# A change to a kernel

A Trainium2 kernel in Tile for eight cores. Each change is traced through the code before it is run; then its result is given, and at the end why.

## The inputs

From the reference program:

~~~python
D_MODEL = 1024
BATCH = 1
SEQ = 1024
DEPTH = 1
N_BRANCH = 4
MIX = D_MODEL // 4
ML_HEADS = 4
ML_DH = MIX // ML_HEADS
ML_CHUNK = 64
GLA_HEADS = 4
GLA_DH = MIX // GLA_HEADS
GLA_RANK = 16
GLA_TAU = 16.0
GLA_CHUNK = 16
CONF_WIDTH = 31
SC_WIDTH = 3
FFN_WIDTH = 3
FFN_HIDDEN = ((8 * D_MODEL // 3 + 255) // 256) * 256
EPS = 1e-6
IN_SPLITS = (
    ("ml_q", MIX), ("ml_k", MIX), ("ml_v", MIX), ("ml_o", MIX),
    ("ml_i", ML_HEADS), ("ml_f", ML_HEADS),
    ("gla_q", MIX), ("gla_k", MIX), ("gla_v", MIX), ("gla_r", MIX), ("gla_a", GLA_RANK),
    ("conf", 2 * MIX),
    ("sc", 3 * MIX),
    ("gate", N_BRANCH * D_MODEL),
)
IN_WIDTH = sum(w for _, w in IN_SPLITS)
kernel_name = "hybrid_gated_mlstm_gla_conformer_shortconv_block"
_drawn_inputs = setup_float32
def setup_float32(seed: int = 0) -> dict:
    key = jax.random.key(0)
    keys = list(jax.random.split(key, 40))
    def nrm(shape, scale):
        return jax.random.normal(keys.pop(), shape, jnp.float32) * scale
    L = DEPTH
    D = D_MODEL
    return {
        "x": nrm((BATCH, SEQ, D), 1.0),
        "c": nrm((BATCH, D), 1.0),
        "ada_w": nrm((L, D, 6 * D), 0.5 * D ** -0.5),
        "ada_b": nrm((L, 6 * D), 0.02),
        "tm_pre_g": 1.0 + nrm((L, D), 0.05),
        "tm_post_g": 1.0 + nrm((L, D), 0.05),
        "cm_pre_g": 1.0 + nrm((L, D), 0.05),
        "cm_post_g": 1.0 + nrm((L, D), 0.05),
        "w_in": nrm((L, D, IN_WIDTH), D ** -0.5),
        "ml_i_bias": nrm((L, ML_HEADS), 0.1),
        "ml_f_bias": 3.0 + nrm((L, ML_HEADS), 0.5),
        "ml_norm_g": 1.0 + nrm((L, MIX), 0.05),
        "w_ml_out": nrm((L, MIX, D), MIX ** -0.5),
        "gla_w_a2": nrm((L, GLA_RANK, MIX), GLA_RANK ** -0.5),
        "gla_a_bias": nrm((L, MIX), 0.1),
        "gla_norm_g": 1.0 + nrm((L, MIX), 0.05),
        "w_gla_out": nrm((L, MIX, D), MIX ** -0.5),
        "conf_dw_w": nrm((L, CONF_WIDTH, MIX), CONF_WIDTH ** -0.5),
        "conf_dw_b": nrm((L, MIX), 0.02),
        "conf_ln_g": 1.0 + nrm((L, MIX), 0.05),
        "conf_ln_b": nrm((L, MIX), 0.02),
        "w_conf_out": nrm((L, MIX, D), MIX ** -0.5),
        "conf_out_b": nrm((L, D), 0.02),
        "sc_dw_w": nrm((L, SC_WIDTH, MIX), SC_WIDTH ** -0.5),
        "w_sc_out": nrm((L, MIX, D), MIX ** -0.5),
        "merge_gate_b": nrm((L, N_BRANCH * D), 0.02),
        "w_o": nrm((L, D, D), D ** -0.5),
        "ffn_w_up": nrm((L, D, 2 * FFN_HIDDEN), D ** -0.5),
        "ffn_dw_w": nrm((L, FFN_WIDTH, 2 * FFN_HIDDEN), FFN_WIDTH ** -0.5),
        "ffn_w_down": nrm((L, FFN_HIDDEN, D), FFN_HIDDEN ** -0.5),
    }
def setup_float32(seed=0):
    import zlib
    import numpy as np
    out = dict(_drawn_inputs(seed))
    spreads = {}
    factors = {'tm_post_g': 3.828,
     'cm_pre_g': 2.903,
     'cm_post_g': 3.894,
     'ml_i_bias': 64.0,
     'ml_norm_g': 8.0,
     'gla_a_bias': 8.0,
     'gla_norm_g': 8.0,
     'conf_dw_b': 8.0,
     'conf_ln_g': 8.0,
     'conf_ln_b': 40.845,
     'conf_out_b': 29.215,
     'merge_gate_b': 8.0}
    for name, (base, spread) in spreads.items():
        noise = np.random.default_rng([zlib.crc32(name.encode()), seed]).standard_normal(out[name].shape)
        drawn = base * np.exp(spread * noise) if base else spread * noise
        out[name] = __import__('jax').numpy.asarray(drawn.astype(out[name].dtype))
    for name, factor in factors.items():
        out[name] = (out[name] * factor).astype(out[name].dtype)
    return out
def setup_inputs():
    return {k: jnp.asarray(v).astype(jnp.bfloat16) for k, v in setup_float32(0).items()}
~~~

## The kernel

This version passes the check below. Parts that the changes do not touch are left out, as marked.

~~~python
import numpy as np
import ml_dtypes
import concourse.bass as bass
import concourse.tile as tile
from concourse import mybir
from concourse import replica_groups as rgm
from concourse.libnrt import PhysicalAddress
BF = mybir.dt.bfloat16
F = mybir.dt.float32
I16 = mybir.dt.int16
A = mybir.ActivationFunctionType
O = mybir.AluOpType
X = mybir.AxisListType.X
ds = bass.ds
G8 = [list(range(8))]
EPS = 1e-6
NEG = -1e30
HW = 352
def input_shard_spec():
    return {
        "x": (None, ("core_a", "core_b", "hbm"), None),
        "c": (None, ("core_a", "core_b", "hbm")),
        "ada_w": (None, ("core_a", "core_b", "hbm"), None),
    }
def _consts():
    bf = ml_dtypes.bfloat16
    s = np.arange(128)[:, None]
    t = np.arange(128)[None, :]
    cb = np.zeros((128, 3, 128), np.float32)
    cb[:, 0] = np.eye(128)
# ... lines 31 to 45 left out
def kernel(tc, ins, outs):
    nc = tc.nc
    V, S, P, T = nc.vector, nc.scalar, nc.gpsimd, nc.tensor
# ... lines 49 to 54 left out
    with tc.sbuf_pool(name="sb", bufs=1) as sb, tc.psum_pool(name="ps", bufs=1) as ps:
        def psum(shape, dt, tag, bufs, name):
            return ps.tile(shape, dt, tag=tag, bufs=bufs, name=name)
        def mm(shape, name, dt=F):
            return psum(shape, dt, "mm", 4, name)
        def sm(shape, name, dt=F):
            return psum(shape, dt, "sm", 4, name)
        def t_(shape, dt, name, **k):
            return sb.tile(shape, dt, name=name, **k)
        live = []
        cap_now = [3.3]
        def ld(out, in_, cost=0.0, q=None, cap=None):
            cap = cap or cap_now[0]
            d = (q or nc.sync).dma_start(out=out, in_=in_)
            if cost:
                tot = 0.0
                for prev, c_ in reversed(live):
                    tot += c_
                    if tot >= cap:
                        tc.add_manual_dep(d.ins, prev.ins.name,
                                          mybir.DependencyInfo(mybir.DependencyClass.Sync, mybir.DependencyReason.DATA),
                                          reason="bounded DMA backlog")
                        break
                live.append((d, cost))
            return d
        def v128(name):
            return ins[name][0, :].rearrange("(r c) -> r c", c=128)
        c_sb = t_([128, 1], BF, "c_sb")
        ada_d = ins["ada_w"][0, :, :]
        ada_t = t_([128, 2048], BF, "ada_t")
        cb = t_([128, 3, 128], BF, "cb")
        R0 = t_([64, 128], BF, "R0")
        w_in = ins["w_in"][0, :, :].rearrange("(k p) c -> p k c", p=128)
        w1 = [t_([128, 8, 128], BF, f"w1_{j}") for j in range(3)]
        wg = [t_([128, 8, 128], BF, f"wg{b}") for b in range(4)]
        x_own = t_([128, 1024], BF, "x_own")
        ld(c_sb[:], ins["c"][0, :].rearrange("(p o) -> p o", o=1))
        for i in range(2):
            ld(x_own[:, 512 * i:512 * i + 512], ins["x"][0, :, 512 * i:512 * i + 512], 0.4)
        ld(ada_t[:], ada_d[:, 0:2048], 1.6)
        pid = nc.sync.partition_id()
        offs = [pid * 128, pid * 128 + 1032, pid * 128 + 2072 + (pid // 4) * 256]
        wsm = t_([128, 8, 80], BF, "wsm")
        R1 = t_([68, 128], BF, "R1")
        R3 = t_([64, 128], BF, "R3")
        warm_in = t_([128, 512], BF, "warm_in")
        R2 = t_([32, 128], BF, "R2")
        ifb = t_([36, 2], BF, "ifb")
        for z in (wsm, R3, ifb):
            P.memset(z[:], 0.0)
        wa2 = t_([16, 256], BF, "wa2")
        cf = t_([4, 644], F, "cf")
        mk = t_([128, 128], I16, "mk")
        co = t_([128, 32], F, "co")
        cob = t_([128, 1024], BF, "cob")
        ada_r = t_([128, 4096], BF, "ada_r", tag="w_up_s")
        ident, ones, negm = cb[:, 0, :], cb[:, 1, :], cb[:, 2, :]
        ndexp, ones4, d4 = cf[:, 0:512], cf[:, 512:640], cf[:, 640:644]
        oneh, ngm, nj0 = co[:, 0:8], co[:, 8:16], co[:, 16:24]
        def load_w1(j):
            for k in (0, 4):
                ld(w1[j][:, k:k + 4], w_in[:, k:k + 4, ds(offs[j], 128)], 0.75)
        def load_wg(b):
            for k in (0, 4):
                ld(wg[b][:, k:k + 4], w_in[:, k:k + 4, ds(pid * 128 + 3352 + 1024 * b, 128)], 0.75)
        ld(cb[:], cb_d[:, :, :], 0.3)
        ld(R0[0:8, :], v128("tm_pre_g"))
        ld(R0[8:56, :], v128("ada_b"))
        def row(r0, n, src):
            ld(R3[r0:r0 + n, :], src)
        ld(wsm[:, :, 0:8], w_in[:, :, 1024:1032], 0.45)
        ld(wsm[:, :, 64:80], w_in[:, :, 2056:2072], 0.45)
        load_w1(0)
        ld(R1[0:6, :], ins["sc_dw_w"][0, :, :].rearrange("k (r c) -> (k r) c", c=128))
        ld(R1[6:68, :], ins["conf_dw_w"][0, :, :].rearrange("k (r c) -> (k r) c", c=128))
        load_w1(1)
        ld(ifb[0:4, 0:1], ins["ml_i_bias"][0, :].rearrange("(p o) -> p o", o=1))
        ld(ifb[32:36, 1:2], ins["ml_f_bias"][0, :].rearrange("(p o) -> p o", o=1))
        ld(wa2[:], ins["gla_w_a2"][0, :, :])
        row(36, 2, v128("gla_a_bias"))
        row(32, 2, v128("ml_norm_g"))
        row(34, 2, v128("gla_norm_g"))
        row(38, 2, v128("conf_dw_b"))
        row(40, 2, v128("conf_ln_g"))
        row(42, 2, v128("conf_ln_b"))
        row(44, 4, ins["merge_gate_b"][0, :].rearrange("(b d) -> b d", b=4)[:, ds(pid * 128, 128)])
        load_w1(2)
        ld(cf[:], cf_d[:, :])
        ld(co[:], co_d[ds(pid, 1), :].to_broadcast([128, 32]))
        load_wg(3)
        ld(mk[:], mk_d[:, :])
        row(8, 8, v128("tm_post_g"))
        row(16, 8, v128("cm_pre_g"))
        row(24, 8, v128("cm_post_g"))
        load_wg(2)
        on1 = t_([128, 128], F, "on1")
        epsh = t_([128, 8], F, "epsh")
        epsc = t_([128, 1], F, "epsc")
        cbias = t_([128, 2], F, "cbias")
        nz = t_([4, 128], F, "nz")
        qzm = t_([128, 2, 2, 128], BF, "qzm")
        qzg = t_([128, 2, 2, 128], BF, "qzg")
        vaug = t_([128, 4, 65], BF, "vaug")
        ATg = t_([128, 4, 128], BF, "ATg")
        pay = t_([128, 140], F, "pay")
        sA = t_([128, 8, 128], BF, "sA")
        sB = t_([128, 8, 128], BF, "sB")
        sC = t_([128, 8, 160], BF, "sC")
        rA = t_([128, 8, 128], BF, "rA")
        rB = t_([128, 8, 128], BF, "rB")
        rC = t_([128, 8, 160], BF, "rC")
        V.memset(warm_in[:], 0.0)
        V.memset(epsc[:], EPS)
        keep = tc.keep_in_program_order
        keep(S.preload_act_table_set("natural_log_exp_and_others"))
        def a2a(dst, src, pat="R p S f -> S p R f"):
            with tc.collective(replica_groups=G8, shared_outs=[dst], sems=1) as cc:
                inc = cc.remote_dma_broadcast_einops(dst, src, remote_sem=cc.sems[0], rearrange=pat)
                cc.wait_inc(cc.sems[0], inc, acquire=[dst])
        def ag(dst, src):
            with tc.collective(replica_groups=G8, shared_outs=[dst], sems=1) as cc:
                inc = cc.remote_dma_broadcast_einops(dst, src, remote_sem=cc.sems[0], repeat="R p f -> S p R f")
                cc.wait_inc(cc.sems[0], inc, acquire=[dst])
        ET = mybir.EngineType
        with tc.manual_schedule(engines={ET.PE, ET.Activation, ET.DVE, ET.Pool}):
            ce = t_([128, 4], F, "ce")
            S.activation(ce[:, 0:1], c_sb[:], A.Exp, scale=-1.0)
            V.tensor_scalar(out=ce[:, 1:2], in0=ce[:, 0:1], scalar1=1.0, scalar2=None, op0=O.add)
            V.reciprocal(ce[:, 2:3], ce[:, 1:2])
            cs = t_([128, 1], BF, "cs")
            V.tensor_tensor(out=cs[:], in0=ce[:, 2:3], in1=c_sb[:], op=O.mult)
            G1 = t_([128, 8], F, "G1")
            ssq = t_([128, 4], F, "ssq")
            rs = t_([128, 2], F, "rs")
            jk = t_([128, 1024], BF, "jk", tag="gs1")
            xs = t_([128, 1024], BF, "xs", tag="gs0")
            xn = [t_([128, 4, 128], BF, f"xn{i}", tag=f"gs{2 + i}") for i in range(2)]
            hT = t_([128, 4, 8, 2, 128], BF, "hT", tag="bigB0")
            pw = mm([128, 512], "warm")
            for i in range(7):
                T.matmul(pw[:], warm_in[:, 0:128], warm_in[:], start=True, stop=True)
            S.activation(jk[:, 0:512], x_own[:, 0:512], A.Square, accum_out=ssq[:, 0:1])
            V.scalar_tensor_tensor(out=jk[:, 512:1024], in0=x_own[:, 512:1024], scalar=1.0, in1=x_own[:, 512:1024],
                                   op0=O.mult, op1=O.mult, accum_out=ssq[:, 1:2])
            V.tensor_scalar(out=ssq[:, 2:3], in0=ssq[:, 1:2], scalar1=1.0 / 1024, scalar2=EPS, op0=O.mult, op1=O.add)
            S.activation(rs[:, 0:1], ssq[:, 0:1], A.Ln, scale=1.0 / 1024, bias=ssq[:, 2:3])
            S.activation(rs[:, 1:2], rs[:, 0:1], A.Exp, scale=-0.5)
            for i in range(2):
                V.tensor_scalar(out=xs[:, 512 * i:512 * i + 512], in0=x_own[:, 512 * i:512 * i + 512], scalar1=rs[:, 1:2], scalar2=None, op0=O.mult)
            def mod_mm(w, n, name):
                pm = sm([128, 32], "pm" + name)
                for i in range(n):
                    T.matmul(pm[:, i:i + 1], w[:, 128 * i:128 * i + 128], cs[:], start=True, stop=True)
                mine = t_([128, n], F, "mm" + name)
                V.tensor_copy(mine[:], pm[:, 0:n])
                ev = t_([128, 8, n], F, "me" + name)
                res = t_([128, n], F, "mr" + name)
                def fin(bias):
                    V.tensor_reduce(out=res[:], in_=ev[:].rearrange("p r i -> p i r"), axis=X, op=O.add)
                    V.tensor_tensor(out=res[:], in0=res[:], in1=bias, op=O.add)
                return res, ev, mine, fin
            mod_t, ev_t, mine_t, fin_t = mod_mm(ada_t, 16, "t")
            def to_cols(R, n, name):
                v = t_([128, n], F, name)
                pv = sm([128, n], "pv", BF)
                T.transpose(pv[:], R[0:n, :], ident[0:n, 0:n])
                V.tensor_copy(v[:], pv[:])
                return v
            SH1 = mod_t[:, 0:8]
            cw = t_([128, 68], BF, "cw")
            xTo = t_([128, 8, 128], BF, "xTo")
            xsq = t_([128, 8, 128], BF, "xsq", tag="wsq")
            hTo = t_([128, 8, 128], BF, "hTo")
            px = [mm([128, 4, 128], "px", BF) for _ in range(2)]
            for k in range(8):
                T.transpose(px[k // 4][:, k % 4, :], xs[:, 128 * k:128 * k + 128], ident)
            V.tensor_copy(xn[0][:], px[0][:])
            S.activation(xn[1][:], px[1][:], A.Copy)
            dsts = [hT[:, c].rearrange("p s k t -> p s (k t)") for c in range(4)]
            with tc.collective(replica_groups=G8, shared_outs=[ev_t[:]] + dsts, sems=5) as cc:
                incs = [cc.remote_dma_broadcast_einops(ev_t[:], mine_t[:], remote_sem=cc.sems[4], repeat="R p f -> S p R f")]
                for c in range(4):
                    src = xn[c // 2][:, 2 * (c % 2):2 * (c % 2) + 2].rearrange("p k t -> p (k t)")
                    incs.append(cc.remote_dma_broadcast_einops(dsts[c], src, remote_sem=cc.sems[c], repeat="R p f -> S p R f"))
                cc.wait_inc(cc.sems[4], incs[0], acquire=[ev_t[:]])
                for c in range(4):
                    cc.wait_inc(cc.sems[c], incs[c + 1], acquire=[dsts[c]])
            v0 = to_cols(R0, 56, "v0")
            pxo = sm([128, 8, 128], "pxo", BF)
            for k in range(8):
                T.transpose(pxo[:, k, :], x_own[:, 128 * k:128 * k + 128], ident)
            S.activation(xTo[:], pxo[:], A.Copy)
            S.activation(xsq[:], xTo[:], A.Square)
            V.memset(R2[:], 0.0)
            V.memset(cob[:], 0.0)
            V.memset(on1[:], 1.0)
            V.memset(epsh[:], -0.5)
            V.memset(cbias[:, 0:1], EPS)
            V.memset(cbias[:, 1:2], float(np.log(0.5)))
            V.memset(nz[:], 0.0)
            for q in (qzm, qzg):
                V.memset(q[64:128, :, 0, :], 0.0)
                V.memset(q[0:64, :, 1, :], 0.0)
            V.memset(vaug[:, :, 64:65], 1.0)
            V.memset(ATg[:], 0.0)
            V.memset(pay[:, 139:140], 0.0)
            V.memset(sC[:, 0, 0:32], 0.0)
            V.tensor_copy(wsm[:, :, 32:36], wsm[:, :, 4:8])
            pvw = sm([128, 68], "pvw", BF)
            T.transpose(pvw[:], R1[:], ident[0:68, 0:68])
            V.tensor_copy(cw[:, 0:6], pvw[:, 0:6])
            V.tensor_scalar(out=cw[:, 6:68], in0=pvw[:, 6:68], scalar1=0.5, scalar2=None, op0=O.mult)
            pxx = sm([128, 128], "pxx")
            for k in range(8):
                T.matmul(pxx[:], ones, xsq[:, k, :], start=k == 0, stop=k == 7)
            sxx = t_([128, 128], F, "sxx")
            S.activation(sxx[:], pxx[:], A.Copy)
            pw = sm([128, 512], "warm")
            for i in range(4):
                T.matmul(pw[:], ident, warm_in[:], start=True, stop=True)
            fin_t(v0[:, 8:24])
            V.scalar_tensor_tensor(out=G1[:], in0=mod_t[:, 8:16], scalar=1.0, in1=v0[:, 0:8], op0=O.add, op1=O.mult)
            for k in range(8):
                if k < 4:
                    V.tensor_scalar(out=hTo[:, k, :], in0=xn[0][:, k, :], scalar1=G1[:, k:k + 1], scalar2=SH1[:, k:k + 1], op0=O.mult, op1=O.add)
                else:
                    S.activation(hTo[:, k, :], xn[1][:, k - 4, :], A.Identity, scale=G1[:, k:k + 1], bias=SH1[:, k:k + 1])
            def modulate(k):
                o = hT[:, k // 2, :, k % 2, :]
                V.tensor_scalar(out=o, in0=o, scalar1=G1[:, k:k + 1], scalar2=SH1[:, k:k + 1], op0=O.mult, op1=O.add)
            wbg = t_([128, 8, 256], BF, "wbg", tag="ada_t")
            ld(wbg[:], w_in[:, :, 2584:2840], 1.6)
            hv = t_([128, 16], F, "hv")
            dg = t_([128, 68, 128], BF, "dg", tag="bigD")
            def diag(eng, i0):
                eng.tensor_tensor(out=dg[:, i0:i0 + 4, :], in0=ident.unsqueeze(1).to_broadcast([128, 4, 128]),
                                  in1=cw[:, i0:i0 + 4].unsqueeze(2).to_broadcast([128, 4, 128]), op=O.mult)
            for i0 in range(0, 32, 4):
                diag(P, i0)
            cap_now[0] = 1.5
            for q in range(4):
                ld(ada_r[:, 1024 * q:1024 * q + 1024], ada_d[:, 2048 + 1024 * q:3072 + 1024 * q], 0.8)
            load_wg(1)
            load_wg(0)
            ld(cob[0:1, :], ins["conf_out_b"][:, :])
            wouts = []
            xa = [t_([128, 4, 1024], BF, f"w_b{h}", tag=f"bigA{h}") for h in range(2)]
            for i, nm in enumerate(("w_sc_out", "w_conf_out", "w_gla_out", "w_ml_out")):
                w = xa[i // 2][:, 2 * (i % 2):2 * (i % 2) + 2, :]
                for k in range(2):
                    ld(w[:, k], ins[nm][0, 128 * k:128 * k + 128, :], 0.8)
                wouts.append(w)
            w_sc, w_conf, w_gla, w_ml = wouts
            w_o = t_([128, 8, 1024], BF, "w_o_s")
            for k in range(8):
                ld(w_o[:, k], ins["w_o"][0, 128 * k:128 * k + 128, :], 0.8)
                if k < 6:
                    g, j = k // 3, k % 3
                    n = 128 if j < 2 else 96
                    ld(R2[9 * g + 3 * j:9 * g + 3 * j + 3, 0:n], ins["ffn_dw_w"][0, :, :][:, ds(pid * HW + 2816 * g + 128 * j, n)])
            dn_d = ins["ffn_w_down"][0, :, :].rearrange("(s r) d -> r s d", r=HW)
            w_dn = []
            def load_dn(j, tag):
                r0, r1 = ((0, 128), (128, 256), (256, 352))[j]
                w = t_([128, 8, 1024], BF, f"w_dn{j}", tag=tag)
                for s4 in range(8):
                    ld(w[0:r1 - r0, s4], dn_d[r0:r1, s4, :], 0.8)
                w_dn.append(w)
            def proj(w, h, name, k0=0, k1=8, p_=None):
                p_ = p_ or mm([128, 512], name)
                for kt in range(k0, k1):
                    T.matmul(toks(p_), w[:, kt, :], hT[:, kt // 2, 4 * h:4 * h + 4, kt % 2, :], start=kt == 0, stop=kt == 7)
                return p_
            def toks(p_):
                return p_[:].rearrange("p (s t) -> p s t", s=4)
            gs = [t_([128, 8, 128], BF, f"gs{i}") for i in range(4)]
            gr = [t_([128, 8, 128], BF, f"gr{i}") for i in range(4)]
            def gate(b, h):
                return proj(wg[b], h, "p2")
            def gate_fin(b, h, p2):
                S.activation(gs[b][:, 4 * h:4 * h + 4, :], toks(p2), A.Tanh, scale=0.5, bias=hv[:, b:b + 1])
            def a2a_many(pairs):
                with tc.collective(replica_groups=G8, shared_outs=[d[:] for d, _, _ in pairs], sems=len(pairs)) as cc:
                    incs = []
                    for i, (d, s_, kind) in enumerate(pairs):
                        kw = {"rearrange": "R p S f -> S p R f"} if kind else {"repeat": "R p f -> S p R f"}
                        incs.append(cc.remote_dma_broadcast_einops(d[:], s_[:], remote_sem=cc.sems[i], **kw))
                    for i, (d, _, _) in enumerate(pairs):
                        cc.wait_inc(cc.sems[i], incs[i], acquire=[d[:]])
            prow = sm([128, 128], "prow")
            for kt in range(8):
                T.matmul(prow[0:80, :], wsm[:, kt, :], hTo[:, kt, :], start=kt == 0, stop=kt == 7)
            rows = t_([4, 9, 128], F, "rows", tag="prod")
            ifb32 = t_([36, 2], F, "ifb32")
            V.tensor_copy(ifb32[:], ifb[:])
            pi, pf = prow[0:4, :], prow[32:36, :]
            ab, mn, ee, ll, lf, bl, zz, cm, ml_ = [rows[:, i, :] for i in range(9)]
            a_sb = t_([16, 128], BF, "a_sb")
            pAB = [mm([128, 512], "p1") for _ in range(4)]
            def ab_step(k0, k1):
                for kt in range(k0, k1):
                    modulate(kt)
                    for i in range(4):
                        proj(w1[i // 2], i % 2, "p1", kt, kt + 1, pAB[i])
            ab_step(0, 2)
            V.tensor_scalar(out=mn, in0=pf, scalar1=ifb32[32:36, 1:2], scalar2=0.0, op0=O.add, op1=O.min)
            V.tensor_copy(a_sb[:], prow[64:80, :])
            S.activation(ab, pf, A.Abs, bias=ifb32[32:36, 1:2])
            S.activation(ee, ab, A.Exp, scale=-1.0)
            S.activation(ll, ee, A.Ln, bias=1.0)
            ab_step(2, 4)
            v1 = to_cols(R3, 48, "v1")
            V.tensor_scalar(out=hv[:, 0:4], in0=v1[:, 44:48], scalar1=0.5, scalar2=None, op0=O.mult)
            V.tensor_scalar(out=hv[:, 4:8], in0=v1[:, 32:36], scalar1=0.5, scalar2=None, op0=O.mult)
            V.tensor_scalar(out=hv[:, 8:12], in0=v1[:, 40:44], scalar1=0.5, scalar2=None, op0=O.mult)
            pla = sm([128, 2, 128], "pla")
            for i in range(2):
                T.matmul(pla[:, i, :], wa2[:, 128 * i:128 * i + 128], a_sb[:], start=True, stop=True)
            ab_step(4, 6)
            V.tensor_tensor(out=lf, in0=mn, in1=ll, op=O.subtract)
            V.tensor_tensor_scan(bl, ones4[:, 0:128], lf, 0.0, O.mult, O.add)
            V.scalar_tensor_tensor(out=zz, in0=pi, scalar=ifb32[0:4, 0:1], in1=bl, op0=O.add, op1=O.subtract)
            V.tensor_tensor_scan(cm, nz[:], zz, -3e38, O.add, O.max)
            la = t_([128, 5, 2, 128], F, "la")
            for i in range(2):
                S.activation(la[:, 0, i, :], pla[:, i, :], A.Abs, bias=v1[:, 36 + i:37 + i])
            S.activation(la[:, 2], la[:, 0], A.Exp, scale=-1.0)
            S.activation(la[:, 3], la[:, 2], A.Ln, bias=1.0)
            for i in range(2):
                V.tensor_scalar(out=la[:, 1, i, :], in0=pla[:, i, :], scalar1=v1[:, 36 + i:37 + i], scalar2=0.0, op0=O.add, op1=O.min)
            V.tensor_tensor(out=ml_, in0=bl, in1=cm, op=O.add)
            ab_step(6, 8)
            for i, s_ in ((0, sA), (2, sB)):
                V.tensor_copy(s_[:, 0:4, :], toks(pAB[i]))
                S.activation(s_[:, 4:8, :], toks(pAB[i + 1]), A.Copy)
            a2a_many([(rA, sA, 1), (rB, sB, 1)])
            for i0 in range(32, 44, 4):
                diag(P, i0)
            sc4 = t_([4, 16], F, "sc4")
            V.tensor_scalar(out=sc4[:, 8:12], in0=d4, scalar1=cm[:, 127:128], scalar2=-1.0, op0=O.mult, op1=O.mult)
            V.tensor_scalar(out=sc4[:, 0:4], in0=d4, scalar1=ml_[:, 127:128], scalar2=None, op0=O.mult)
            V.tensor_scalar(out=sc4[:, 4:8], in0=d4, scalar1=bl[:, 127:128], scalar2=None, op0=O.mult)
            V.tensor_tensor(out=la[:, 4], in0=la[:, 1], in1=la[:, 3], op=O.subtract)
            bg = t_([128, 2, 128], F, "bgc")
            for i in range(2):
                V.tensor_tensor_scan(bg[:, i, :], on1[:], la[:, 4, i, :], 0.0, O.mult, O.add)
            pE = sm([128, 4, 128], "pE")
            T.matmul(pE[:], ident, negm.unsqueeze(1).to_broadcast([128, 4, 128]), start=True, stop=False)
            for h in range(4):
                T.matmul(pE[:, h, :], ndexp[:, 128 * h:128 * h + 128], cm, start=False, stop=h == 3)
            pS = sm([128, 24], "pS")
            T.matmul(pS[:, 12:16], zz, d4, start=True, stop=True)
            T.matmul(pS[:, 0:12], ones4[:, 0:128], sc4[:, 0:12], start=True, stop=True)
            p20 = proj(w1[2], 0, "p1")
            bg4 = bg[:].rearrange("p a (i s) -> p a i s", i=4)
            D3 = t_([128, 2, 320], F, "D3", tag="hx")
# ... lines 411 to 414 left out
            def decay(i):
                n = 32 * (i + 1)
                V.tensor_tensor(out=D3[:, :, o3[i]:o3[i] + n], in0=bg[:, :, n - 1:n].to_broadcast([128, 2, n]), in1=bg[:, :, 0:n], op=O.subtract)
# ... lines 418 to 424 left out
            PW = t_([128, 4, 128], BF, "PW")
# ... lines 426 to 428 left out
            S.activation(sC[:, 1:5, 0:32], toks(p20)[:, :, 96:128], A.Copy)
            V.tensor_scalar(out=qzm[0:64, :, 0, :], in0=rA[0:64, 0:2, :], scalar1=0.125, scalar2=None, op0=O.mult)
            V.tensor_scalar(out=qzm[64:128, :, 1, :], in0=rA[64:128, 0:2, :], scalar1=0.125, scalar2=None, op0=O.mult)
            pT = sm([128, 4, 128], "pT", BF)
            for i in range(4):
                T.transpose(pT[:, i, :], rA[:, 2 + i, :], ident)
            p21 = proj(w1[2], 1, "p1")
            ktm = t_([128, 256], BF, "ktm")
            vtg = t_([128, 256], BF, "vtg")
# ... lines 438 to 440 left out
            V.tensor_tensor(out=vw[:], in0=vaug[:], in1=wst[:].unsqueeze(2).to_broadcast([128, 4, 65]), op=O.mult)
            V.tensor_scalar(out=pay[:, 137:139], in0=bg[:, :, 127:128].rearrange("p a o -> p (a o)"), scalar1=1.0 / 16, scalar2=None, op0=O.mult)
            EqI = t_([128, 2, 128], BF, "EqI")
            D1 = t_([128, 2, 4, 32], F, "D1")
# ... lines 445 to 463 left out
            for a in range(2):
                T.matmul(pSt[:, a, :], ktm[:, 128 * a:128 * a + 128], vw[:, 2 * a:2 * a + 2, :], start=True, stop=True)
            V.tensor_copy(pm_[0:64], pSt[0:64, :, 0:65])
            V.tensor_copy(pm_[64:128], pSt[64:128, :, 65:130])
            pTg = sm([128, 4, 128], "pTg", BF)
            for i in range(2):
                T.transpose(pTg[:, i, :], rB[:, 4 + i, :], ident)
            for a in range(2):
                T.transpose(pTg[:, 2 + a, :], kB[:, a, 192:320], ident)
            kdt = t_([128, 2, 128], BF, "kdt")
            V.tensor_copy(kdt[:], pTg[:, 2:4, :])
# ... lines 475 to 477 left out
            for a in range(2):
                T.matmul(pSg[:, a, :], kdt[:, a, :], vtg[:, 128 * a:128 * a + 128], start=True, stop=True)
            V.tensor_copy(pg_[0:64], pSg[0:64, :, 0:64])
            S.activation(pg_[64:128], pSg[64:128, :, 64:128], A.Copy)
# ... lines 482 to 488 left out
            keep(S.preload_act_table_set("exp_and_others"))
            for i0 in (44, 48, 52):
                diag(P, i0)
            diag(V, 56)
            diag(V, 60)
            diag(V, 64)
            p31 = gate(3, 1)
            mod_r, ev_r, mine_r, fin_r = mod_mm(ada_r, 32, "r")
            w_up = t_([128, 8, 2, HW], BF, "w_up_s")
            up_d = ins["ffn_w_up"][0, :, :].rearrange("(k p) c -> p k c", p=128)
            for g in range(2):
                for k in range(0, 8, 2):
                    ld(w_up[:, k:k + 2, g, :], up_d[:, k:k + 2, ds(pid * HW + 2816 * g, HW)], 0.55)
            gate_fin(3, 0, p30)
            gate_fin(3, 1, p31)
            V.tensor_scalar(out=qzg[0:64, :, 0, :], in0=rB[0:64, 0:2, :], scalar1=0.125, scalar2=None, op0=O.mult)
            V.tensor_scalar(out=qzg[64:128, :, 1, :], in0=rB[64:128, 0:2, :], scalar1=0.125, scalar2=None, op0=O.mult)
            a2a_many([(gr[3], gs[3], 1), (ev_r, mine_r, 0)])
            pQ = sm([128, 2, 2, 128], "pQ")
            for a in range(2):
                T.matmul(pQ[:, a], rA[:, 2 + a, :], qzm[:, a], start=True, stop=True)
            pS2 = sm([128, 8], "pS2")
            T.matmul(pS2[:, 0:4], bl, d4, start=True, stop=True)
            T.matmul(pS2[:, 4:8], ml_, d4, start=True, stop=True)
            colv = t_([128, 8], F, "colv")
            S.activation(colv[:], pS2[:], A.Copy)
# ... lines 515 to 531 left out
            for h in range(4):
                T.matmul(pN[:, h, :], ATm[:, h, :], vaug[:, h, :], start=True, stop=True)
            pG = sm([128, 2, 2, 128], "pG")
            for a in range(2):
                T.matmul(pG[:, a], kA[:, a, :], qA[:, a], start=True, stop=True)
            for a in range(2):
                for i in range(1, 4):
                    n = 32 * i
                    T.matmul(pG[0:n, a, :, n:n + 32], kB[:, a, o3[i - 1]:o3[i - 1] + n], qB[:, a, :, n - 32:n],
                             start=True, stop=True, skip_group_check=True)
            nI = t_([128, 4, 65], F, "nI")
            S.activation(nI[:], pN[:], A.Copy)
            sw = t_([128, 2, 130], BF, "sw")
            V.tensor_tensor(out=sw[:], in0=rC[:, 4:6, 30:160], in1=rC[:, 6:8, 30:160], op=O.mult)
            V.copy_predicated(ATg[:], mk[:].unsqueeze(1).to_broadcast([128, 4, 128]), pG[:].rearrange("p a b t -> p (a b) t"))
            cu = t_([128, 2, 160], BF, "cu")
            V.scalar_tensor_tensor(out=cu[:], in0=cth[:], scalar=1.0, in1=rC[:, 0:2, :], op0=O.add, op1=O.mult)
            pbg = sm([128, 2, 128], "pbg")
            for i in range(2):
                for kt in range(8):
                    T.matmul(pbg[:, i, :], wbg[:, kt, 128 * i:128 * i + 128], hTo[:, kt, :], start=kt == 0, stop=kt == 7)
            scbg = t_([128, 2, 128], BF, "scbg")
            S.activation(scbg[:], pbg[:], A.Copy)
# ... lines 555 to 560 left out
            GM = t_([128, 10, 8], F, "GM")
# ... lines 562 to 570 left out
            L = t_([128, 6, 8], F, "Lw")
# ... lines 572 to 592 left out
            def prods(eng, c0, n, w_, j0, j1):
                nj = j1 - j0
                eng.tensor_tensor(out=prod[:, j0:j1, c0:c0 + 2 * n].rearrange("p j (a e) -> p j a e", a=2),
                                  in0=stb[:, j0:j1, c0:c0 + 2 * n].rearrange("p j (a e) -> p j a e", a=2),
                                  in1=w_[:, :, j0:j1].rearrange("p a j -> p j a").unsqueeze(3).to_broadcast([128, nj, 2, n]), op=O.mult)
# ... lines 598 to 601 left out
            V.tensor_tensor(out=cs3[:, 1], in0=cs3[:, 1], in1=cs3[:, 3], op=O.subtract)
            V.tensor_scalar(out=cs3[:, 2], in0=cs3[:, 3], scalar1=-1.0, scalar2=None, op0=O.mult)
            V.tensor_tensor(out=qI[:], in0=qzg[:], in1=EqI[:].unsqueeze(2).to_broadcast([128, 2, 2, 128]), op=O.mult)
            S.activation(ex3[:], cs3[:, 0:3], A.Exp)
# ... lines 606 to 610 left out
            def conv(i):
                for k in range(31):
                    T.matmul(pc[:, i, :], dg[:, 6 + 2 * k + i, :], cu[:, i, 2 + k:130 + k], start=k == 0, stop=k == 30)
# ... lines 614 to 631 left out
            for j in range(8):
                T.matmul(pC[:], ident, prod[:, j, :], start=j == 0, stop=j == 7)
            Cst = t_([128, 258], BF, "Cst")
            S.activation(Cst[:], pC[:], A.Copy)
# ... lines 636 to 640 left out
            def branch(b, w, u):
                pys = []
                for hh in range(2):
                    py = mm([128, 4, 128], "py")
                    for k4 in range(4):
                        kt = 4 * hh + k4
                        for i in range(2):
                            T.matmul(py[:, k4, :], w[:, i, 128 * kt:128 * kt + 128], u[:, i, :], start=i == 0,
                                     stop=(i == 1 and b != 2))
                        if b == 2:
                            T.matmul(py[:, k4, :], cob[:, 128 * kt:128 * kt + 128], ones, start=False, stop=True)
                    pys.append(py)
                return pys
            def gated(b, pys, hh, t=slice(0, 128)):
                hs = slice(4 * hh, 4 * hh + 4)
                V.scalar_tensor_tensor(out=mg[b][:, hs, t], in0=gr[b][:, hs, t], scalar=1.0, in1=pys[hh][:, :, t], op0=O.add, op1=O.mult)
            p10 = gate(1, 0)
            pX = sm([128, 4, 65], "pX")
            for h in range(4):
                a, b = h // 2, h % 2
                T.matmul(pX[:, h, :], qzm[:, a, b, :], Cst[:, 65 * a:65 * a + 65], start=True, stop=True)
            pO = sm([128, 4, 64], "pO")
            for h in range(4):
                a, b = h // 2, h % 2
                T.matmul(pO[:, h, :], ATg[:, h, :], vtg[:, 64 * h:64 * h + 64], start=True, stop=False)
                T.matmul(pO[:, h, :], qI[:, a, b, :], Cst[:, 130 + 64 * a:194 + 64 * a], start=False, stop=True)
            pct = sm([128, 2, 128], "pct", BF)
            for i in range(2):
                T.transpose(pct[:, i, :], cd[:, i, :], ident)
            H = t_([128, 8, 64], F, "H")
            hq = t_([128, 8, 64], F, "hq")
# ... lines 672 to 684 left out
            V.tensor_tensor(out=hx[:, 0], in0=hx[:, 0], in1=hx[:, 1], op=O.add)
            V.tensor_scalar(out=bag[:, 2:3], in0=bag[:, 1:2], scalar1=EPS, scalar2=None, op0=O.add)
            P.tensor_tensor(out=bag[:, 3:4], in0=bag[:, 2:3], in1=epsh[:, 0:1], op=O.pow)
            dn = hx[:, 0, :, 64:65].rearrange("p h o -> p (h o)")
            V.scalar_tensor_tensor(out=den[:, 0], in0=dn, scalar=-1.0, in1=dn, op0=O.mult, op1=O.max)
# ... lines 690 to 699 left out
            V.tensor_scalar(out=hs2[:, 0:4], in0=hss[:, 0, 0:4], scalar1=1.0 / 64, scalar2=EPS, op0=O.mult, op1=O.add)
            P.tensor_tensor(out=hss[:, 1], in0=hs2[:], in1=epsh[:], op=O.pow)
            V.tensor_tensor(out=Hn[:], in0=H[:], in1=hss[:, 1].unsqueeze(2).to_broadcast([128, 8, 64]), op=O.mult)
            V.tensor_tensor(out=og[:, 2:4], in0=og[:, 2:4], in1=rB[:, 6:8, :], op=O.mult)
# ... lines 704 to 707 left out
            for i in range(2):
                T.transpose(pcn[:, i, :], cn[:, 128 * i:128 * i + 128], ident)
            cv = t_([128, 2, 128], F, "cv")
            for i in range(2):
# ... lines 712 to 726 left out
            for i in range(4):
                T.transpose(pu[:, i, :], Hn[:, 2 * i:2 * i + 2, :].rearrange("p a b -> p (a b)"), ident)
            V.tensor_tensor(out=uT[:], in0=pu[:], in1=og[:], op=O.mult)
            keep(S.preload_act_table_set("natural_log_exp_and_others"))
            bc = [128, 8, 64]
            GB = [t_([128, 8, 64], BF, f"GB{i}", tag=("D1", "PW", "ATm")[i]) for i in range(3)]
# ... lines 733 to 737 left out
            def branch_t(b, w, u, t):
                py = mm([128, 8, 64], "py")
                for kt in range(8):
                    for i in range(2):
                        T.matmul(py[:, kt, :], w[:, i, 128 * kt:128 * kt + 128], u[:, i, t], start=i == 0, stop=(i == 1 and b != 2))
                    if b == 2:
                        T.matmul(py[:, kt, :], cob[:, 128 * kt:128 * kt + 128], ones[:, 0:64], start=False, stop=True)
                return py
            def gated_t(b, py, t):
                V.scalar_tensor_tensor(out=mg[b][:, :, t], in0=gr[b][:, :, t], scalar=1.0, in1=py[:], op0=O.add, op1=O.mult)
            def add_t(a, b, t):
                V.tensor_tensor(out=mg[a][:, :, t], in0=mg[a][:, :, t], in1=mg[b][:, :, t], op=O.add)
            def branches(t):
                return [branch_t(1, w_gla, uT[:, 2:4], t), branch_t(2, w_conf, uc, t), branch_t(0, w_ml, uT[:, 0:2], t)]
            def merge(ys, t, mid=None):
                gated_t(1, ys[0], t)
                add_t(1, 3, t)
                gated_t(2, ys[1], t)
                add_t(1, 2, t)
                if mid:
                    mid()
                gated_t(0, ys[2], t)
                add_t(0, 1, t)
# ... lines 761 to 763 left out
            def warm_on(rhs, n):
                pw = sm([128, 512], "warm")
                for i in range(n):
                    T.matmul(pw[:], ident, rhs, start=True, stop=True)
            warm_on(mg[1][:, :, 0:64], 3)
            mgd = mg[0]
# ... lines 770 to 780 left out
            def w_o_part(p3, h, d0):
                for i in range(p3.shape[1]):
                    for kt in range(8):
                        T.matmul(p3[:, i, :], w_o[:, kt, 128 * (d0 + i):128 * (d0 + i) + 128], mgd[:, kt, tsl[h]], start=kt == 0, stop=kt == 7)
            def colsum(sq):
                pq = sm([128, 64], "pq")
                for k in range(8):
                    T.matmul(pq[:], ones, sq[:, k, :], start=k == 0, stop=k == 7)
                return pq
            def rstd(src, i, scale, bias):
                S.activation(rst[:, i, 0, :], src, A.Ln, scale=scale, bias=cbias[:, 0:1])
                if bias is None:
                    S.activation(rst[:, i, 1, :], rst[:, i, 0, :], A.Exp, scale=-0.5)
                else:
                    S.activation(rst[:, i, 1, :], rst[:, i, 0, :], A.Exp, scale=-0.5, bias=bias)
                return rst[:, i, 1, :]
            def rows_(r_, n=8):
                return r_.unsqueeze(1).to_broadcast([128, n, 64])
            def post_sq(h, p3):
                n = p3[0].shape[1]
                sls = ((p3[0], slice(0, n)), (p3[1], slice(n, 8)))
                for p_, sl in sls:
                    S.activation(ysq[:, h, sl], p_[:], A.Square)
                    V.tensor_tensor(out=wy[:, h, sl], in0=p_[:], in1=GB[0][:, sl], op=O.mult)
                for p_, sl in sls:
                    S.activation(wsq[:, h, sl], wy[:, h, sl], A.Square)
                    V.tensor_tensor(out=wx[:, h, sl], in0=wy[:, h, sl], in1=xTo[:, sl, tsl[h]], op=O.mult)
            def post(h):
# ... lines 809 to 819 left out
                V.tensor_tensor(out=q, in0=q, in1=sxx[:, tsl[h]], op=O.add)
                V.tensor_scalar(out=q, in0=q, scalar1=0.0, scalar2=None, op0=O.max)
                r2 = rstd(q, 2 + h, 1.0 / 1024, None)
                V.tensor_tensor(out=x1h[:, :, tsl[h]], in0=wr[:, h], in1=xTo[:, :, tsl[h]], op=O.add)
# ... lines 824 to 835 left out
            def x1_tr(h):
                n = 62 if h == 0 else 66
                px1_ = sm([128, 8, 128], "px1", BF)
                for o_, t in ((0, slice(2, 64)),) if h == 0 else ((0, slice(64, 128)), (64, slice(0, 2))):
                    for d in range(8):
                        T.transpose(px1_[o_:o_ + t.stop - t.start, d, :], x1h[:, d, t], ident)
                S.activation(x1t[h][0:n, :], px1_[0:n].rearrange("p a b -> p (a b)"), A.Copy)
# ... lines 843 to 855 left out
            def mid_b():
                p3b = [sm([128, 6, 64], "p3b"), sm([128, 2, 64], "p3b")]
                w_o_part(p3b[0], 1, 0)
                w_o_part(p3b[1], 1, 6)
                load_dn(2, "w_o_s")
                post_sq(1, p3b)
            def end_b():
                for _ in post(1):
                    pass
                keep(S.preload_act_table_set("silu_and_others"))
            v2 = to_cols(R2, 18, "v2")
            U = [[t_([128, 1160], BF, f"U{j}{g}", tag=(f"w1_{j}", f"wg{j}")[g]) for g in range(2)] for j in range(3)]
# ... lines 868 to 873 left out
            NT = (62, 66)
            def up(h, j, between=None, after=None):
                M = 128 if j < 2 else 96
# ... lines 877 to 904 left out
            def up_act(h, j, accs):
                M = 128 if j < 2 else 96
# ... lines 907 to 942 left out
            def down_mm(h, acts, p_, d0, n_d):
                for d in range(d0, d0 + n_d):
                    for j in range(3):
                        M = 128 if j < 2 else 96
                        for s in range(8):
                            T.matmul(p_[:, d - d0, 0:NT[h]], w_dn[j][0:M, s, 128 * d:128 * d + 128], acts[j][0:M, s, :],
                                     start=(j == 0 and s == 0), stop=(j == 2 and s == 7))
            rcol = t_([128, 2, 2], F, "rcol")
            def down_sq(h, p_, d0, n_d):
                n, sl = NT[h], slice(d0, d0 + n_d)
                S.activation(fsq[:, sl, 0:n], p_[:, :, 0:n], A.Square)
                V.tensor_tensor(out=ob[h][:, sl], in0=p_[:, :, 0:n], in1=Gc[:, sl].unsqueeze(2).to_broadcast([128, n_d, n]), op=O.mult)
            dps = {}
            def down_tr(h, d0, n_d):
                n = NT[h]
                if h not in dps:
                    dps[h] = (sm([128, 8, 128], "po", BF), sm([128, 8], "pqf"))
                po, pq = dps[h]
                for k in range(d0, d0 + n_d):
                    T.matmul(pq[0:n, 0:1], fsq[:, k, 0:n], ones[:, 0:1], start=k == 0, stop=k == 7)
                for d in range(d0, d0 + n_d):
                    T.transpose(po[0:n, d, :], ob[h][:, d, :], ident)
# ... lines 965 to 1001 left out
~~~

## The check

Each version is built for the chip and then run in the instruction-level simulator with its race detector on. The run must end, and the outputs must be finite and agree with the reference within bounds. A version can fail by a data race, a semaphore race, a deadlock, NaN or inf, wrong values, a read of memory that it has not written, or a refusal by the build. The simulator fills memory that was never written with NaN and refuses most reads of bytes that still belong to an earlier tile. Tile gives a tile its slot at its first write; tiles of one tag take their slots in the order in which the code first writes them, while other ready work may be reordered; a deadlock over slots is found when the kernel is built.

## Change 1, to the kernel above

~~~diff
--- before.py
+++ after.py
@@ -88,7 +88,7 @@
         w1 = [t_([128, 8, 128], BF, f"w1_{j}") for j in range(3)]
         wg = [t_([128, 8, 128], BF, f"wg{b}") for b in range(4)]
         x_own = t_([128, 1024], BF, "x_own")
-        ld(c_sb[:], ins["c"][0, :].rearrange("(p o) -> p o", o=1))
+        ld(c_sb[:], ins["c"][0, :].rearrange("(p o) -> p o", o=1), q=nc.scalar)
         for i in range(2):
             ld(x_own[:, 512 * i:512 * i + 512], ins["x"][0, :, 512 * i:512 * i + 512], 0.4)
         ld(ada_t[:], ada_d[:, 0:2048], 1.6)
@@ -111,9 +111,9 @@
         ident, ones, negm = cb[:, 0, :], cb[:, 1, :], cb[:, 2, :]
         ndexp, ones4, d4 = cf[:, 0:512], cf[:, 512:640], cf[:, 640:644]
         oneh, ngm, nj0 = co[:, 0:8], co[:, 8:16], co[:, 16:24]
-        def load_w1(j):
+        def load_w1(j, cap=None):
             for k in (0, 4):
-                ld(w1[j][:, k:k + 4], w_in[:, k:k + 4, ds(offs[j], 128)], 0.75)
+                ld(w1[j][:, k:k + 4], w_in[:, k:k + 4, ds(offs[j], 128)], 0.75, cap=cap)
         def load_wg(b):
             for k in (0, 4):
                 ld(wg[b][:, k:k + 4], w_in[:, k:k + 4, ds(pid * 128 + 3352 + 1024 * b, 128)], 0.75)
@@ -125,27 +125,27 @@
         ld(wsm[:, :, 0:8], w_in[:, :, 1024:1032], 0.45)
         ld(wsm[:, :, 64:80], w_in[:, :, 2056:2072], 0.45)
         load_w1(0)
-        ld(R1[0:6, :], ins["sc_dw_w"][0, :, :].rearrange("k (r c) -> (k r) c", c=128))
-        ld(R1[6:68, :], ins["conf_dw_w"][0, :, :].rearrange("k (r c) -> (k r) c", c=128))
-        load_w1(1)
         ld(ifb[0:4, 0:1], ins["ml_i_bias"][0, :].rearrange("(p o) -> p o", o=1))
         ld(ifb[32:36, 1:2], ins["ml_f_bias"][0, :].rearrange("(p o) -> p o", o=1))
         ld(wa2[:], ins["gla_w_a2"][0, :, :])
         row(36, 2, v128("gla_a_bias"))
+        load_w1(1, 9.0)
         row(32, 2, v128("ml_norm_g"))
         row(34, 2, v128("gla_norm_g"))
         row(38, 2, v128("conf_dw_b"))
         row(40, 2, v128("conf_ln_g"))
         row(42, 2, v128("conf_ln_b"))
         row(44, 4, ins["merge_gate_b"][0, :].rearrange("(b d) -> b d", b=4)[:, ds(pid * 128, 128)])
+        row(8, 8, v128("tm_post_g"))
+        row(16, 8, v128("cm_pre_g"))
+        row(24, 8, v128("cm_post_g"))
         load_w1(2)
         ld(cf[:], cf_d[:, :])
         ld(co[:], co_d[ds(pid, 1), :].to_broadcast([128, 32]))
+        ld(R1[0:6, :], ins["sc_dw_w"][0, :, :].rearrange("k (r c) -> (k r) c", c=128))
+        ld(R1[6:68, :], ins["conf_dw_w"][0, :, :].rearrange("k (r c) -> (k r) c", c=128))
         load_wg(3)
         ld(mk[:], mk_d[:, :])
-        row(8, 8, v128("tm_post_g"))
-        row(16, 8, v128("cm_pre_g"))
-        row(24, 8, v128("cm_post_g"))
         load_wg(2)
         on1 = t_([128, 128], F, "on1")
         epsh = t_([128, 8], F, "epsh")
@@ -191,7 +191,7 @@
             xn = [t_([128, 4, 128], BF, f"xn{i}", tag=f"gs{2 + i}") for i in range(2)]
             hT = t_([128, 4, 8, 2, 128], BF, "hT", tag="bigB0")
             pw = mm([128, 512], "warm")
-            for i in range(7):
+            for i in range(9):
                 T.matmul(pw[:], warm_in[:, 0:128], warm_in[:], start=True, stop=True)
             S.activation(jk[:, 0:512], x_own[:, 0:512], A.Square, accum_out=ssq[:, 0:1])
             V.scalar_tensor_tensor(out=jk[:, 512:1024], in0=x_own[:, 512:1024], scalar=1.0, in1=x_own[:, 512:1024],
@@ -234,6 +234,11 @@
             with tc.collective(replica_groups=G8, shared_outs=[ev_t[:]] + dsts, sems=5) as cc:
                 incs = [cc.remote_dma_broadcast_einops(ev_t[:], mine_t[:], remote_sem=cc.sems[4], repeat="R p f -> S p R f")]
                 for c in range(4):
+                    if c == 2:
+                        P.memset(R2[:], 0.0)
+                        P.memset(cob[:], 0.0)
+                        P.memset(epsh[:], -0.5)
+                        P.memset(ATg[:], 0.0)
                     src = xn[c // 2][:, 2 * (c % 2):2 * (c % 2) + 2].rearrange("p k t -> p (k t)")
                     incs.append(cc.remote_dma_broadcast_einops(dsts[c], src, remote_sem=cc.sems[c], repeat="R p f -> S p R f"))
                 cc.wait_inc(cc.sems[4], incs[0], acquire=[ev_t[:]])
@@ -245,10 +250,7 @@
                 T.transpose(pxo[:, k, :], x_own[:, 128 * k:128 * k + 128], ident)
             S.activation(xTo[:], pxo[:], A.Copy)
             S.activation(xsq[:], xTo[:], A.Square)
-            V.memset(R2[:], 0.0)
-            V.memset(cob[:], 0.0)
             V.memset(on1[:], 1.0)
-            V.memset(epsh[:], -0.5)
             V.memset(cbias[:, 0:1], EPS)
             V.memset(cbias[:, 1:2], float(np.log(0.5)))
             V.memset(nz[:], 0.0)
@@ -256,22 +258,14 @@
                 V.memset(q[64:128, :, 0, :], 0.0)
                 V.memset(q[0:64, :, 1, :], 0.0)
             V.memset(vaug[:, :, 64:65], 1.0)
-            V.memset(ATg[:], 0.0)
             V.memset(pay[:, 139:140], 0.0)
             V.memset(sC[:, 0, 0:32], 0.0)
             V.tensor_copy(wsm[:, :, 32:36], wsm[:, :, 4:8])
-            pvw = sm([128, 68], "pvw", BF)
-            T.transpose(pvw[:], R1[:], ident[0:68, 0:68])
-            V.tensor_copy(cw[:, 0:6], pvw[:, 0:6])
-            V.tensor_scalar(out=cw[:, 6:68], in0=pvw[:, 6:68], scalar1=0.5, scalar2=None, op0=O.mult)
             pxx = sm([128, 128], "pxx")
             for k in range(8):
                 T.matmul(pxx[:], ones, xsq[:, k, :], start=k == 0, stop=k == 7)
             sxx = t_([128, 128], F, "sxx")
             S.activation(sxx[:], pxx[:], A.Copy)
-            pw = sm([128, 512], "warm")
-            for i in range(4):
-                T.matmul(pw[:], ident, warm_in[:], start=True, stop=True)
             fin_t(v0[:, 8:24])
             V.scalar_tensor_tensor(out=G1[:], in0=mod_t[:, 8:16], scalar=1.0, in1=v0[:, 0:8], op0=O.add, op1=O.mult)
             for k in range(8):
@@ -289,8 +283,6 @@
             def diag(eng, i0):
                 eng.tensor_tensor(out=dg[:, i0:i0 + 4, :], in0=ident.unsqueeze(1).to_broadcast([128, 4, 128]),
                                   in1=cw[:, i0:i0 + 4].unsqueeze(2).to_broadcast([128, 4, 128]), op=O.mult)
-            for i0 in range(0, 32, 4):
-                diag(P, i0)
             cap_now[0] = 1.5
             for q in range(4):
                 ld(ada_r[:, 1024 * q:1024 * q + 1024], ada_d[:, 2048 + 1024 * q:3072 + 1024 * q], 0.8)
@@ -351,18 +343,25 @@
             ab, mn, ee, ll, lf, bl, zz, cm, ml_ = [rows[:, i, :] for i in range(9)]
             a_sb = t_([16, 128], BF, "a_sb")
             pAB = [mm([128, 512], "p1") for _ in range(4)]
-            def ab_step(k0, k1):
+            def ab_step(k0, k1, js=(0, 1)):
                 for kt in range(k0, k1):
-                    modulate(kt)
-                    for i in range(4):
+                    if 0 in js:
+                        modulate(kt)
+                    for i in [2 * j + h for j in js for h in range(2)]:
                         proj(w1[i // 2], i % 2, "p1", kt, kt + 1, pAB[i])
-            ab_step(0, 2)
+            ab_step(0, 4, (0,))
             V.tensor_scalar(out=mn, in0=pf, scalar1=ifb32[32:36, 1:2], scalar2=0.0, op0=O.add, op1=O.min)
             V.tensor_copy(a_sb[:], prow[64:80, :])
             S.activation(ab, pf, A.Abs, bias=ifb32[32:36, 1:2])
             S.activation(ee, ab, A.Exp, scale=-1.0)
             S.activation(ll, ee, A.Ln, bias=1.0)
-            ab_step(2, 4)
+            ab_step(0, 4, (1,))
+            pvw = sm([128, 68], "pvw", BF)
+            T.transpose(pvw[:], R1[:], ident[0:68, 0:68])
+            V.tensor_copy(cw[:, 0:6], pvw[:, 0:6])
+            V.tensor_scalar(out=cw[:, 6:68], in0=pvw[:, 6:68], scalar1=0.5, scalar2=None, op0=O.mult)
+            for i0 in range(0, 32, 4):
+                diag(P, i0)
             v1 = to_cols(R3, 48, "v1")
             V.tensor_scalar(out=hv[:, 0:4], in0=v1[:, 44:48], scalar1=0.5, scalar2=None, op0=O.mult)
             V.tensor_scalar(out=hv[:, 4:8], in0=v1[:, 32:36], scalar1=0.5, scalar2=None, op0=O.mult)
~~~

### Trace

1. The diff, hunk by hunk.
- `c_sb` load: issuing queue moves from `nc.sync` to `nc.scalar`; buffer `c_sb` [128,1].
- `load_w1(j, cap=None)`: passes a backlog cap to `ld`; buffers `w1_0..2`.
- Load order: the two `R1` loads move behind the `co` load, `load_w1(1, 9.0)` moves behind the `gla_a_bias` row, and the rows at 8, 16 and 24 move before `load_w1(2)`.
- First warm-up: 7 to 9 matmuls into `pw`, tag `mm`.
- Collective: at `c == 2`, four `P.memset` calls on `R2`, `cob`, `epsh`, `ATg`.
- The four `V.memset` calls on those tiles go; the `pvw` block and the second warm-up (both tag `sm`) leave this place.
- `diag(P, i0)` for 0..28 leaves its place.
- `ab_step` gains `js`; its first two calls become `(0, 4, (0,))` and `(0, 4, (1,))`; the `pvw` block and the eight diags land after them.

2. `c_sb` on the ACT queue. A plain DMA from ACT is HWDGE, which the Trainium skill's DMA page lists for SP and ACT, so the operand is legal. The writer is this DMA; the first readers are `S.activation(ce[:, 0:1], c_sb[:], A.Exp, scale=-1.0)` and the `cs` multiply. Does ACT issue order alone have to order the load with the activation? No: both accesses name `c_sb`, and Tile emits the completion wait on the tile. The load needs nothing computed, so ACT cannot wait on itself.

3. Caps. `cap = cap or cap_now[0]` gives 3.3 by default and 9.0 for `load_w1(1, 9.0)`. Costs in `live` before its first half: 0.4 + 0.4 + 1.6 + 0.3 + 0.45 + 0.45 + 0.75 + 0.75 = 5.1. The reverse sum reaches 5.1, below 9, so no edge is added; the second half sees 5.85, again none. For `load_w1(2)` at 3.3 the sum goes 0.75, 1.5, 2.25, 3.0, 3.45, so the edge names an earlier `wsm` load. Every edge runs from a later DMA to an earlier one already traced. No cycle comes from the caps.

4. Moved loads. `R1[0:6]` and `R1[6:68]` cover all 68 rows read by `T.transpose(pvw[:], R1[:], ident[0:68, 0:68])`, and they are still written in code before the transpose. `R3` rows 8..47 are all loaded and rows 0..7 come from the `P.memset` over `z`; `to_cols(R3, 48, "v1")` reads 0..47. Rows 8, 16, 24 keep their sources and counts. `ifb`, `wa2`, `cf`, `co` and `mk` keep their bytes. Nothing is read earlier than its load.

5. Warm-up of 9. Each matmul has `start=True, stop=True` on `warm_in`, memset earlier. The same [128,512] fp32 bank is overwritten nine times. Nothing reads it.

6. The memsets in the collective. `if c == 2:` runs once, after sends for `ev_t`, c=0 and c=1. The tiles are SBUF, which GpSimd may write; none is in `shared_outs`, and none is a send source (`mine_t`, `xn`). Could Pool stall so that a peer waits for ever? A memset of a fresh tile waits for no reader: `R2`, `cob`, `epsh`, `ATg` carry their own tags in the printed lines. So Pool proceeds to c=2 and c=3, and `cc.wait_inc` still follows all five sends. Whether the context accepts a foreign engine instruction is not shown by the code; the Trainium skill does not say. No printed line forbids it, and that stays a residual risk.

7. Who uses the four tiles later. `ld(cob[0:1, :], ...)` and `ld(R2[9 * g + 3 * j: ...])` come after the memset in code, so they are writes after a write on the same tile, ordered by Tile across Pool and SP. `V.copy_predicated(ATg[:], ...)` is much later and crosses Pool to DVE through the tracked tile. `epsh` is read by `P.tensor_tensor(... in1=epsh[:, 0:1], op=O.pow)`, now Pool after Pool. Can core k read another core's partitions? The GPSIMD page warns that consecutive Pool instructions are no barrier between cores when partitions differ; here each partition of `epsh` is written and read by the core that owns its 16 partitions, and Tile tracks the pair as well. The value stays -0.5.

8. The `sm` ring, four buffers, in first-write order: `pm`, `pv`(v0), `pxo`, `pxx`, `prow`, `pvw`, `pv`(v1), `pla`, `pE`, `pS`. Before, `pvw` and `warm` stood round `pxx`. Is a tile reused while its reader stands behind the writer? If taken cyclically, `prow` takes slot 0 after `pm` (read by `V.tensor_copy(mine[:], pm[:, 0:n])`), `pvw` slot 1 after `v0` is copied, `pv` slot 2 after the `pxo` copy, `pla` slot 3 after `sxx`. `pE` would need `prow`, whose last reader is the `zz` line with `in0=pi`, earlier in code than the `pE` matmul. `pS` needs `pvw`, read by the `cw` lines. All readers precede the writers that need their slots.

9. The `mm` ring: `warm`, `px`, `px`, then `pAB[0..3]`. The new first writes are pAB[0], pAB[1] at kt=0 of the first call and pAB[2], pAB[3] at kt=0 of the second, so order 0,1,2,3 holds. pAB[0] takes the free fourth buffer and the others reuse buffers whose readers (`xn` copies) are earlier. The next `mm` tile, `p20`, is written after the copies into `sA` and `sB`.

10. The `ab_step` loop. With js=(0,): the list is [0, 1]; kt=0 runs `modulate(0)` then proj with `start=True`; kt=3 ends with stop false. With js=(1,): no modulate, list [2, 3], kt=0 starts, kt=3 open. `ab_step(4, 6)` uses (0, 1), list [0,1,2,3], modulating 4 and 5; `ab_step(6, 8)` stops at kt=7. Each pAB receives kt 0..7 once, and each `hT` slice is modulated exactly once, before any read. Skipping modulate for j=1 is therefore right; modulating twice would have been the fault.

11. Open groups during the `pvw` transpose. A 2-byte transpose clears the written-bits of its own bank as `first_mm` does, by the PSUM page. Does it clear a pAB group at kt=4? `pvw` is an `sm` tile and the pAB groups sit in `mm` tiles; two live PSUM tiles do not share a bank. 68 columns is even with unit step, so pairs land aligned.

12. In-order wait cycle. PE: proj j=0 waits for DVE modulates 0..3; proj j=1 for `w1_1`; then the transpose for `R1`. DVE: modulates, `mn`, `a_sb`, then the `cw` copies wait for the transpose. Pool: `diag` waits for `cw`, then the later send of `sA`. `w1_1` and `R1` wait on no result of these engines: their edges are on earlier loads. No edge points back.

13. `diag` after the move. `cw[:, 0:6]` and `cw[:, 6:68]` are written just before, so columns 0..31 exist. `dg[:, 0:32]` has its writers before 32..43 and the rest; `conv` reads `dg[:, 6 + 2 * k + i, :]` far later. The lines that might read `dg` between 411 and 463 are partly left out, but they stand after the new place. The removed second warm-up wrote a tile with no reader.

14. Weighing. No fault was met. The riskiest access is the set of `P.memset` calls between sends of one collective; it closes on `shared_outs=[ev_t[:]] + dsts` naming none of the four tiles and on the later DMAs being tracked writes to the same tiles. Second is the split `ab_step`, closed by `if 0 in js:` and by kt covering 0..7 once for every pAB. The forecast is a pass, with the collective context's treatment of foreign instructions as the main doubt.

Verdict before the run: it passes the check (chance of passing: 83 in 100).

### Result

The version passed the check.

## Why change 1 passed

A near version read memory that it had not written, or went out of bounds:

~~~text
concourse.bass_interp.WorkerFailure: Worker process crashed during simulation: 2 (exit code 1), 3 (exit code 1), 4 (exit code 1), 6 (exit code 1), 7 (exit code 1), 8 (exit code 1)
Worker 2 raised RuntimeError: Attempt to read data for sbuf tensor cw_239 (id: 59) accessed memory that's uninitialized
(The other workers' errors are in this exception's `raised`, and on stderr.)
~~~

From that version to this one:

~~~diff
--- before.py
+++ after.py
@@ -284,6 +284,4 @@
                 eng.tensor_tensor(out=dg[:, i0:i0 + 4, :], in0=ident.unsqueeze(1).to_broadcast([128, 4, 128]),
                                   in1=cw[:, i0:i0 + 4].unsqueeze(2).to_broadcast([128, 4, 128]), op=O.mult)
-            for i0 in range(0, 32, 4):
-                diag(P, i0)
             cap_now[0] = 1.5
             for q in range(4):
@@ -363,4 +361,6 @@
             V.tensor_copy(cw[:, 0:6], pvw[:, 0:6])
             V.tensor_scalar(out=cw[:, 6:68], in0=pvw[:, 6:68], scalar1=0.5, scalar2=None, op0=O.mult)
+            for i0 in range(0, 32, 4):
+                diag(P, i0)
             v1 = to_cols(R3, 48, "v1")
             V.tensor_scalar(out=hv[:, 0:4], in0=v1[:, 44:48], scalar1=0.5, scalar2=None, op0=O.mult)
~~~

The place where this could most easily have broken is the move of `cw`'s writers. The original kernel wrote `cw` from `pvw` first and ran `for i0 in range(0, 32, 4): diag(P, i0)` later. The change moves the transpose of `R1` and the writes `V.tensor_copy(cw[:, 0:6], ...)` and `out=cw[:, 6:68]` behind `ab_step(0, 4, (1,))`.

The near version moved those writes but left the eight Pool diags behind the definition of `diag`. Its run stopped with an attempt to read "sbuf tensor cw_239" that was "uninitialized". The message names the tile but not the instruction; the reader is `in1=cw[:, i0:i0 + 4]` in one of these diags, since moving this loop alone removed the fault and that operand is its only access to `cw`. The passing version differs only in where that loop stands: directly after the two `cw` writes.

The deciding rule comes from the check and the message: SBUF must be written before a `tensor_tensor` such as the one in `diag` reads it. Tile tracks dependencies from the accesses as the code traces them, so a write traced later does not feed an earlier read.

With the loop after the writes, the eight calls read columns 0 to 31, all covered by 0:6 and 6:68, and Tile makes Pool wait for DVE. The later diags, from 32 on, also follow the writes. `R1[0:6]` and `R1[6:68]` are loaded before the transpose.

The trace in hindsight. The forecast was right. Step 13 decided it: "`cw[:, 0:6]` and `cw[:, 6:68]` are written just before". Step 14 ranked the memsets and the split `ab_step` as riskier; the near run failed at `cw`.

Step 9 is false in "the others reuse buffers whose readers (`xn` copies) are earlier": on its cyclic order that holds for pAB[2] and pAB[3], while pAB[1] takes the buffer of `warm`, which has no reader. Step 12 is false in "their edges are on earlier loads": the `R1` loads have cost 0, and `w1_1` sums to 5.1 and 5.85 below 9.0, so none carries a manual edge.

Step 6's doubt about memsets inside the collective is settled for build and simulator; the chip was not run.

To carry over. When the writes of a tile are moved later in a Tile kernel, list every reader of that tile, including reads inside helper calls such as `diag`, and check that each is still traced after the writes.
